# A change to a kernel

A Trainium2 kernel in Tile for eight cores. Each change is traced through the code before it is run; then its result is given, and at the end why.

## The inputs

From the reference program:

~~~python
D_MODEL = 2048
BATCH = 1
SEQ = 512
DEPTH = 1
MIX_WIDTH = D_MODEL
CONV_CH = MIX_WIDTH // 2
CONV_GROUPS = 8
CONV_K = 31
GDN_HEAD_DIM = 128
GDN_V_HEADS = (MIX_WIDTH // 2) // GDN_HEAD_DIM
GDN_QK_HEADS = GDN_V_HEADS // 2
GDN_K_WIDTH = GDN_QK_HEADS * GDN_HEAD_DIM
GDN_V_WIDTH = GDN_V_HEADS * GDN_HEAD_DIM
SHORT_CONV_K = 4
CHUNK = 64
D_FF = ((8 * D_MODEL // 3 + 255) // 256) * 256
FFN_CONV_K = 3
EPS = 1e-6
IN_WIDTH = 2 * CONV_CH + 2 * GDN_K_WIDTH + 2 * GDN_V_WIDTH + 2 * GDN_V_HEADS
kernel_name = "hymba_style_conformer_conv_gated_deltanet_convffn"
_drawn_inputs = setup_float32
def setup_float32(seed: int = 0) -> dict:
    key = jax.random.key(0)
    ks = jax.random.split(key, 24)
    L = DEPTH
    def nrm(k, shape, scale):
        return jax.random.normal(k, shape, jnp.float32) * scale
    dt = jnp.exp(jax.random.uniform(ks[10], (L, GDN_V_HEADS), jnp.float32,
                                    np.log(1e-3).astype(np.float32), np.log(1e-1).astype(np.float32)))
    return {
        "x": nrm(ks[0], (BATCH, SEQ, D_MODEL), 1.0),
        "mix_norm_g": 1.0 + nrm(ks[1], (L, D_MODEL), 0.02),
        "w_in": nrm(ks[2], (L, D_MODEL, IN_WIDTH), D_MODEL ** -0.5),
        "conv_dw_w": nrm(ks[3], (L, CONV_K, CONV_CH), CONV_K ** -0.5),
        "conv_dw_b": nrm(ks[4], (L, CONV_CH), 0.02),
        "conv_ln_g": 1.0 + nrm(ks[5], (L, CONV_CH), 0.02),
        "conv_ln_b": nrm(ks[6], (L, CONV_CH), 0.02),
        "conv_pw_w": nrm(ks[7], (L, CONV_CH, CONV_CH), CONV_CH ** -0.5),
        "conv_pw_b": nrm(ks[8], (L, CONV_CH), 0.02),
        "gdn_conv_w": nrm(ks[9], (L, SHORT_CONV_K, 2 * GDN_K_WIDTH + GDN_V_WIDTH), SHORT_CONV_K ** -0.5),
        "gdn_a_log": jnp.log(jax.random.uniform(ks[11], (L, GDN_V_HEADS), jnp.float32, 1.0, 16.0)),
        "gdn_dt_bias": dt + jnp.log(-jnp.expm1(-dt)),
        "gdn_norm_g": 1.0 + nrm(ks[12], (L, GDN_HEAD_DIM), 0.02),
        "w_out": nrm(ks[13], (L, MIX_WIDTH, D_MODEL), MIX_WIDTH ** -0.5),
        "ffn_norm_g": 1.0 + nrm(ks[14], (L, D_MODEL), 0.02),
        "w_up": nrm(ks[15], (L, D_MODEL, 2 * D_FF), D_MODEL ** -0.5),
        "ffn_conv_w": nrm(ks[16], (L, FFN_CONV_K, D_FF), FFN_CONV_K ** -0.5),
        "ffn_conv_b": nrm(ks[17], (L, D_FF), 0.02),
        "w_down": nrm(ks[18], (L, D_FF, D_MODEL), D_FF ** -0.5),
        "final_norm_g": 1.0 + nrm(ks[19], (D_MODEL,), 0.02),
    }
def setup_float32(seed=0):
    import zlib
    import numpy as np
    out = dict(_drawn_inputs(seed))
    spreads = {}
    factors = {'mix_norm_g': 3.407,
     'conv_dw_b': 19.443,
     'conv_ln_g': 44.416,
     'conv_ln_b': 52.816,
     'conv_pw_b': 35.264,
     'gdn_norm_g': 7.378,
     'ffn_norm_g': 11.71,
     'ffn_conv_b': 16.857,
     'final_norm_g': 8.491}
    for name, (base, spread) in spreads.items():
        noise = np.random.default_rng([zlib.crc32(name.encode()), seed]).standard_normal(out[name].shape)
        drawn = base * np.exp(spread * noise) if base else spread * noise
        out[name] = __import__('jax').numpy.asarray(drawn.astype(out[name].dtype))
    for name, factor in factors.items():
        out[name] = (out[name] * factor).astype(out[name].dtype)
    return out
def setup_inputs():
    return {k: jnp.asarray(v).astype(jnp.bfloat16) for k, v in setup_float32(0).items()}
~~~

## The kernel

This version passes the check below. Parts that the changes do not touch are left out, as marked.

~~~python
from concourse import mybir
import concourse.bass as bass
BF = mybir.dt.bfloat16
F32 = mybir.dt.float32
I32 = mybir.dt.int32
ALU = mybir.AluOpType
ACTF = mybir.ActivationFunctionType
GRP = [list(range(8))]
EPS = 1e-6
AX8 = ("core_a", "core_b", "hbm")
def input_shard_spec():
    return {
        "ffn_norm_g": (None, AX8),
        "conv_dw_w": (None, None, AX8),
        "conv_dw_b": (None, AX8),
        "conv_ln_g": (None, AX8),
        "conv_ln_b": (None, AX8),
        "conv_pw_w": (None, None, AX8),
        "conv_pw_b": (None, AX8),
        "w_out": (None, None, AX8),
        "ffn_conv_w": (None, None, AX8),
        "ffn_conv_b": (None, AX8),
        "w_down": (None, AX8, None),
    }
def kernel(tc, ins, outs):
    nc = tc.nc
    out = outs[0]
    PE, DVE, ACT, POOL, SP = nc.tensor, nc.vector, nc.scalar, nc.gpsimd, nc.sync
    with tc.sbuf_pool(name="keep", bufs=1) as kp, tc.psum_pool(name="ps", bufs=1) as pp:
        mix_cm = tc.sbuf_pool(name="mix", bufs=1)
        mp = mix_cm.__enter__()
        def T(shape, dt=BF, name=None, pool=None, tag=None, bufs=None):
            kw = {}
            if tag is not None:
                kw["tag"] = tag
            if bufs is not None:
                kw["bufs"] = bufs
            return (pool or mp).tile(shape, dt, name=name, **kw)
        def PS(shape, dt=F32, name=None, tag="ps", bufs=4):
            return pp.tile(shape, dt, name=name, tag=tag, bufs=bufs)
        def sync_dep(inst, on, why):
            tc.add_manual_dep(inst.ins, on.ins.name, mybir.DependencyInfo(mybir.DependencyClass.Sync, mybir.DependencyReason.DATA),
                              reason=why)
# ... lines 44 to 59 left out
        def xs(t, c):
            return x2[c // 2][:, t, c % 2, :]
        def ld_w(dst, off, rows=slice(0, 2048)):
            return SP.dma_start(out=dst, in_=win[rows, off].rearrange("(k p) c -> p k c", p=128))
        def rsqrt(dst, src, scale):
            n = dst.shape[0]
            ACT.activation(dst, src, ACTF.Ln, scale=scale, bias=epst[0:n])
            ACT.activation(dst, dst, ACTF.Exp, scale=-0.5)
        xg = T([128, 16, 512], name="xg")
        class Proj:
            def __init__(self, w, s, nm, tk=slice(0, 512)):
                self.w, self.s, self.nm, self.tk, self.p = w, s, nm, tk, None
            def go(self, k0, k1):
                if self.p is None:
                    self.p = PS([128, self.tk.stop - self.tk.start], name=f"pj{self.nm}", tag="acc")
                for k in range(k0, k1):
                    PE.matmul(self.p[:], self.w[:, k, self.s, :], xg[:, k, self.tk], start=(k == 0), stop=(k == 15))
# ... lines 77 to 137 left out
            def lm(ls):
                for l in ls:
                    DVE.tensor_scalar(tmpm[:, l % 4, :], yl[:], float(1 << l), -1.0, ALU.is_ge, ALU.mult)
                for l in ls:
                    DVE.scalar_tensor_tensor(lmask[:, l, :], yl[:], float(2 << l), tmpm[:, l % 4, :], ALU.is_lt, ALU.mult)
            def squares(c, ts=(0, 1, 2, 3)):
                for t in ts:
                    if t % 2 == 0 or (t, c) == (3, 3):
                        junk = T([128, 512], name=f"junk{c}{t}", tag="SQ", bufs=2)
                        DVE.scalar_tensor_tensor(junk[:], xs(t, c), 1.0, xs(t, c), ALU.mult, ALU.mult, accum_out=ss[:, t, c:c + 1])
                    else:
                        junk = T([128, 512], name=f"junk{c}{t}", tag="SG", bufs=2)
                        ACT.activation(junk[:], xs(t, c), ACTF.Square, accum_out=ss[:, t, c:c + 1])
# ... lines 151 to 155 left out
            def row_rstd():
                DVE.tensor_reduce(sst[:], ss[:], mybir.AxisListType.X, ALU.add)
                rsqrt(rst[:], sst[:], 1.0 / 2048)
                for c in range(4):
                    DVE.tensor_scalar(dgt[:, c, :], identf[:], rst[:, c:c + 1], None, ALU.mult)
            def row_bcast():
                for c in range(4):
                    PE.matmul(psr[:, c * 128:(c + 1) * 128], onesf[:], dgt[:, c, :], start=True, stop=True)
# ... lines 164 to 252 left out
        wo = [T([128, 8, 256], name=f"wo{i}", pool=kp, tag=f"xgh1{i}") for i in range(2)]
        def load_wo():
            for i in range(2):
                SP.dma_start(out=wo[1 - i][:], in_=ins["w_out"][0, 1024 - 1024 * i:2048 - 1024 * i, :].rearrange(
                    "(k p) c -> p k c", p=128))
        ENG = {mybir.EngineType.PE, mybir.EngineType.Activation, mybir.EngineType.DVE}
        man = tc.manual_schedule(engines=ENG)
        man.__enter__()
        def clampy(src, nm, n=512):
            y = T([128, n], name=f"y{nm}", tag="YC", bufs=2)
            DVE.tensor_scalar(y[:], src, -43.0, None, ALU.max)
            return y
        def sig1(y, nm, n=512):
            e = T([128, n], F32, name=f"e{nm}", tag="f32", bufs=5)
            ACT.activation(e[:], y[:], ACTF.Exp, scale=-1.0)
            return e
        def sig2(e):
            ACT.activation(e[:], e[:], ACTF.Ln, bias=1.0)
        def sig3(e, nm, n=512):
            g = T([128, n], name=f"g{nm}", tag="SG", bufs=2)
            ACT.activation(g[:], e[:], ACTF.Exp, scale=-1.0)
            return g
        def sigm(y, nm, n=512):
            e = sig1(y, nm, n)
            sig2(e)
            return sig3(e, nm, n)
        def scaled(i, nm):
            buf = T([128, 515], name=f"cb{nm}")
            DVE.memset(buf[:, 0:3], 0.0)
            return buf, [lambda h=h: DVE.tensor_tensor(
                buf[:, 3 + 256 * h:259 + 256 * h], kq8[h][:, bass.ds(hpv * 2 + i, 1), :].rearrange("p o f -> p (o f)"),
                rsb[:, 256 * h:256 * h + 256], ALU.mult) for h in range(2)]
        def scaled_ps(psrc, nm):
            buf = T([128, 515], name=f"cb{nm}")
            DVE.memset(buf[:, 0:3], 0.0)
            DVE.tensor_tensor(buf[:, 3:515], psrc[:], rsb[:], ALU.mult)
            return buf
        def short_conv(buf, d0, nm, t0=0, n=512):
            pc = PS([128, n], name=f"pc{nm}")
            for j in range(4):
                PE.matmul(pc[:], dgs[:, d0 + j, :], buf[:, t0 + j:t0 + j + n], start=(j == 0), stop=(j == 3))
            return pc
        pv = Proj(wvz, 0, "v")
        pz = [Proj(wvz, 1, f"z{h}", slice(256 * h, 256 * h + 256)) for h in range(2)]
        row_bcast()
        for h in range(2):
# ... lines 299 to 375 left out
        V = {}
        def ag_in():
            V["ag"] = T([128, 512], name="ag", tag="A2")
            DVE.tensor_tensor(V["ag"][:], pg.p[:], rsb[:], ALU.mult)
            V["yag"] = clampy(V["ag"][:], "a")
        def facs():
            fac = T([128, 4, 4], F32, name="fac")
            DVE.tensor_copy(fac[:, 0, :], lnb[:])
            DVE.tensor_copy(fac[:, 3, :], pgr[:, :, 127])
            DVE.tensor_tensor(fac[:, 1, :], lnb[:], gc[:], ALU.add)
            DVE.tensor_tensor(fac[:, 2, :], fac[:, 3, :], gc[:], ALU.subtract)
            V["ef"] = T([128, 4, 4], F32, name="ef")
            ACT.activation(V["ef"][:], fac[:], ACTF.Exp)
            V["dmn"] = T([128, 4, 128], F32, name="dmn", tag="dmn")
            DVE.tensor_scalar(V["dmn"][:], dif[:], 0.0, None, ALU.min)
        def eg_():
            V["eg"] = T([128, 4, 128], name="eg")
            ACT.activation(V["eg"][:], pgr[:], ACTF.Exp)
# ... lines 394 to 400 left out
        def level_mask(l, h):
            cs = slice(2 * h, 2 * h + 2)
            (DVE if l < 3 else POOL).tensor_tensor(nl[:, l, cs], lb[:, cs], lmask[:, l, :].unsqueeze(1).to_broadcast([128, 2, 128]), ALU.mult)
# ... lines 404 to 426 left out
        def later(fn, cost=0.0):
            fill.append((cost, fn))
        def F(us):
            while fill and us > 0:
                cost, fn = fill.pop(0)
                fn()
                us -= cost
            while fill and fill[0][0] == 0.0:
                fill.pop(0)[1]()
        def mm(pj, k0, k1):
            for k in range(k0, k1):
                later(lambda k=k: pj.go(k, k + 1), 0.263 * (pj.tk.stop - pj.tk.start) / 512)
        def sig_steps(key, y, n=512):
            def a():
                V["e" + key] = sig1(y(), key, n)
            def b():
                sig2(V["e" + key])
            def c():
                V["g" + key] = sig3(V["e" + key], key, n)
            return a, b, c
        def ub_in():
            av = T([128, 512], name="av", tag="A1")
            DVE.tensor_tensor(av[:], pa.p[:], rsb[:], ALU.mult)
            ub = T([128, 542], name="ub")
            DVE.memset(ub[:, 0:30], 0.0)
            DVE.tensor_tensor(ub[:, 30:542], V["ga"][:], av[:], ALU.mult)
            V["ub"] = ub
        def dT_():
            V["dT"] = T([128, 4, 128], name="dT")
            ACT.activation(V["dT"][:], V["dmn"][:], ACTF.Exp)
            DVE.tensor_tensor(V["dT"][:], V["dT"][:], minc[:].unsqueeze(1).to_broadcast([128, 4, 128]), ALU.mult)
        def dgs_v():
            for i in range(8, 12):
                DVE.tensor_scalar(dgs[:, i, :], identb[:], prmA[:, i:i + 1], None, ALU.mult)
        prm = T([128, 5], F32, name="prm")
        cb = T([128, 1], F32, name="cb")
        def col(i):
            return prm[:, i:i + 1]
        def conv_par():
            pstb = PS([128, 5], BF, name="pstb")
            PE.transpose(pstb[:], prmb[:], identb[0:5, 0:5])
            DVE.tensor_copy(prm[:], pstb[:])
            dwb = T([128, 1], name="dwb")
            DVE.tensor_copy(dwb[:], pstb[:, 0:1])
            V["dwb"] = dwb
        def conv_par2():
            dwb = V["dwb"]
            pcb = PS([128, 1], name="pcb")
            PE.matmul(pcb[:], cmat[:], dwb[:], start=True, stop=True)
            DVE.tensor_copy(cb[:], pcb[:])
        pus = {}
        def conv_mm(h, j):
            if j == 0:
                pus[h] = PS([128, 256], name=f"pu{h}", tag="acc")
            PE.matmul(pus[h][:], dgw[:, j, :], V["ub"][:, j + 256 * h:j + 256 * h + 256], start=(j == 0), stop=(j == 30))
        def gather(dst, src, stream, pat="R p f -> S p R f"):
            with tc.collective(replica_groups=GRP, shared_outs=[dst], sems=1, stream=stream) as cc:
                inc = cc.remote_dma_broadcast_einops(dst, src, remote_sem=cc.sems[0], repeat=pat)
                cc.wait_inc(cc.sems[0], inc, acquire=[dst])
# ... lines 486 to 488 left out
        def tail(h):
            W = {}
            def s1():
                W["sq"] = T([128, 256], name=f"sqc{h}", tag="SQ", bufs=2)
                ACT.activation(W["sq"][:], pus[h][:], ACTF.Square, bias=cb[:])
            def s2():
                pvr = PS([128, 256], name=f"pvr{h}")
                PE.matmul(pvr[:], onesm[:], W["sq"][:], start=True, stop=True)
                W["rl"] = T([128, 256], F32, name=f"rl{h}", tag="f32", bufs=5)
                rsqrt(W["rl"][:], pvr[:], 1.0)
            def s3(mid=None):
                un = T([128, 256], F32, name=f"un{h}", tag="f32", bufs=5)
                DVE.scalar_tensor_tensor(un[:], pus[h][:], cb[:], W["rl"][:], ALU.add, ALU.mult)
                if mid:
                    mid()
                DVE.tensor_scalar(un[:], un[:], col(1), col(2), ALU.mult, ALU.add)
                W["un"] = un
                W["y"] = clampy(un[:], f"u{h}", 256)
            def s4(*mids):
                e = sig1(W["y"], f"u{h}", 256)
                if mids:
                    mids[0]()
                sig2(e)
                if mids:
                    mids[1]()
                W["g"] = sig3(e, f"u{h}", 256)
            def s5():
                um = T([128, 256], name=f"umine{h}")
                DVE.tensor_tensor(um[:], W["un"][:], W["g"][:], ALU.mult)
                gather(uall[:, :, h * 256:(h + 1) * 256], um[:], f"u{h}")
            return s1, s2, s3, s4, s5
        pps = {}
        def pointwise(h, k0=0, k1=8):
            tk = slice(h * 256, (h + 1) * 256)
            if k0 == 0:
                pps[h] = PS([128, 256], name=f"pp{h}", tag="acc")
            pp_ = pps[h]
            for k in range(k0, k1):
                PE.matmul(pp_[:], wpw[:, k, :], uall[:, k, tk], start=(k == 0), stop=(k == 7))
            if k1 < 8:
                return
            am = T([128, 256], name=f"amine{h}")
            ACT.activation(am[:], pp_[:], ACTF.Identity, bias=col(3))
            gather(aall[:, :, tk], am[:], f"a{h}")
        def kt():
            pkt = PS([128, 4, 128], BF, name="pkt")
            for c in range(4):
                PE.transpose(pkt[:, c, :], kn[:, c, :], identb[:])
            kT = T([128, 4, 128], name="kT", tag="YC", bufs=2)
            ACT.copy(kT[:], pkt[:])
            V["kbg"] = T([128, 4, 128], name="kbg")
            V["kd"] = T([128, 4, 128], name="kd")
            for nm, i in (("kbg", 1), ("kd", 2)):
                POOL.tensor_tensor(V[nm][:], kT[:], V["ef"][:, i, :].unsqueeze(2).to_broadcast([128, 4, 128]), ALU.mult)
        def v1():
            V["vb0"] = scaled_ps(pv.p, "v")
        def v4():
            pvt = PS([128, 4, 128], BF, name="pvt")
            for c in range(4):
                PE.transpose(pvt[:, c, :], V["vs"][:, c * 128:(c + 1) * 128], identb[:])
            V["vb"] = T([128, 4, 128], name="vb")
            for c in range(4):
                DVE.tensor_scalar(V["vb"][:, c, :], pvt[:, c, :], V["ef"][:, 0, c:c + 1], None, ALU.mult)
        def conv_steps(key, buf, d0):
            def one(j):
                if j == 0:
                    V["pc" + key] = PS([128, 512], name=f"pc{key}")
                PE.matmul(V["pc" + key][:], dgs[:, d0 + j, :], buf()[:, j:j + 512], start=(j == 0), stop=(j == 3))
                if j == 3:
                    V["y" + key] = clampy(V["pc" + key][:], key)
            return [(lambda j=j: one(j), 0.263) for j in range(4)]
        def v3():
            V["vs"] = T([128, 512], name="sv")
            DVE.tensor_tensor(V["vs"][:], V["pcv"][:], V["gv"][:], ALU.mult)
        def q3():
            V["qs"] = T([128, 512], name="sq")
            DVE.tensor_tensor(V["qs"][:], V["pcq"][:], V["gq"][:], ALU.mult)
            V["sqq"] = T([128, 512], name="sqq", tag="SQ", bufs=2)
            DVE.tensor_tensor(V["sqq"][:], V["qs"][:], V["qs"][:], ALU.mult)
        def q4():
            pn = PS([128, 512], name="pnq")
            PE.matmul(pn[:], onesb[:, 0:128], V["sqq"][:], start=True, stop=True)
            r = T([128, 512], F32, name="rq", tag="f32", bufs=5)
            rsqrt(r[:], pn[:], 1.0)
            V["qn"] = T([128, 4, 128], name="qn")
            DVE.scalar_tensor_tensor(V["qn"][:].rearrange("p c f -> p (c f)"), V["qs"][:], 128.0 ** -0.5, r[:], ALU.mult, ALU.mult)
        def q5():
            pqk = PS([128, 4, 128], name="pqk")
            for c in range(4):
                PE.matmul(pqk[:, c, :], kn[:, c, :], V["qn"][:, c, :], start=True, stop=True)
            V["pqk"] = pqk
            V["qk"] = T([128, 4, 128], name="qk")
            V["qg"] = T([128, 4, 128], name="qg")
            POOL.tensor_tensor(V["qg"][:], V["qn"][:], V["eg"][:], ALU.mult)
        zs = T([128, 512], name="zs")
        def z1(h):
            tk = slice(h * 256, h * 256 + 256)
            V[f"zz{h}"] = T([128, 256], name=f"zz{h}", tag=f"A{2 - h}")
            DVE.tensor_tensor(V[f"zz{h}"][:], pz[h].p[:], rsb[:, tk], ALU.mult)
            V[f"yz{h}"] = clampy(V[f"zz{h}"][:], f"z{h}", 256)
        z3 = [sig_steps(f"z{h}", lambda h=h: V[f"yz{h}"], 256) for h in range(2)]
        def z2(h):
            DVE.tensor_tensor(zs[:, h * 256:h * 256 + 256], V[f"zz{h}"][:], V[f"gz{h}"][:], ALU.mult)
        t0, t1 = tail(0), tail(1)
        def cm(h, j0, j1):
            for j in range(j0, j1):
                later(lambda j=j: conv_mm(h, j), 0.131)
        prf = T([128, 26], F32, name="prf", pool=kp)
        gfin = T([128, 256], name="gfin", pool=kp)
        selb = T([128, 2, 32], name="selb", pool=kp)
        bsum = T([128, 128], F32, name="bsum", pool=kp)
        def ffn_par():
            pst3 = PS([128, 26], BF, name="pst3")
            PE.transpose(pst3[:], prm3[:], identb[0:26, 0:26])
            DVE.tensor_copy(prf[:], pst3[:])
        def ffn_sel():
            selq = T([128, 128], name="selq")
            xm = T([128, 128], I32, name="xm", tag="YC", bufs=2)
            DVE.tensor_scalar(xm[:], ii[:], 112, None, ALU.bitwise_and)
            DVE.scalar_tensor_tensor(selq[:], jj[:], 16.0, xm[:], ALU.mult, ALU.is_equal)
            V["selq"] = selq
        def tail_sel():
            xm2 = T([128, 128], I32, name="xm2", tag="YC", bufs=2)
            DVE.tensor_scalar(xm2[:], xo[:], 15, None, ALU.bitwise_and)
            DVE.tensor_scalar(bsum[:], xm2[:], 0.0, None, ALU.is_equal)
            xm3 = T([128, 32], I32, name="xm3")
            DVE.tensor_scalar(xm3[:], jj[:, 0:32], 15, None, ALU.bitwise_and)
            for q in range(2):
                DVE.scalar_tensor_tensor(selb[:, q, :], ii[:, 0:32], -16.0 * q, xm3[:], ALU.add, ALU.is_equal)
        def ffn_par2():
            selq = V["selq"]
            pgf = PS([128, 256], name="pgf")
            PE.matmul(pgf[:], selq[0:8, :], g8[:], start=True, stop=True)
            ACT.copy(gfin[:], pgf[:])
        x1g, ssr, xres, p1s, xbs = [], [], [], {}, []
        def wo_1(h, m, k0, k1):
            tk = slice(h * 256, (h + 1) * 256)
            w, src = (wo[1], oall) if h == 0 else (wo[0], aall)
            if k0 < 0:
                p1s[h, m] = PS([128, 256], name=f"p1{h}{m}", tag="acc")
                for t in range(2):
                    PE.matmul(p1s[h, m][:, t * 128:(t + 1) * 128], xr[:, 2 * h + t, m * 128:(m + 1) * 128], identb[:],
                              start=(t == 0), stop=False, skip_group_check=True)
            for k in range(max(k0, 0), k1):
                PE.matmul(p1s[h, m][:], w[:, k, m * 128:(m + 1) * 128], src[:, k, tk], start=False, stop=False,
                          skip_group_check=True)
        def send(dst, src, stream, pat):
            with tc.collective(replica_groups=GRP, shared_outs=[dst], sems=1, stream=stream) as cc:
                inc = cc.remote_dma_broadcast_einops(dst, src, remote_sem=cc.sems[0], repeat=pat)
                cc.wait_inc(cc.sems[0], inc, acquire=[dst])
        def wo_2(h):
            tk = slice(h * 256, (h + 1) * 256)
            w, src = (wo[0], aall) if h == 0 else (wo[1], oall)
            xb = T([128, 2, 256], name=f"xb{h}", pool=kp)
            xgm = T([128, 2, 256], name=f"xgm{h}", pool=kp)
            sqx = T([128, 2, 256], name=f"sqx{h}", tag="SQ", bufs=2)
            xgh = [T([128, 8, 256], name=f"xgh{h}{m}", pool=kp, tag=f"xgh{h}{m}") for m in range(2)]
            ssm = T([1, 256], F32, name=f"ssm{h}", pool=kp)
            ssh = T([8, 256], F32, name=f"ssh{h}", pool=kp)
            pss = PS([1, 256], name=f"pss{h}")
            xbs.append(xb)
            x1g.append(xgh)
            ssr.append(ssh)
            for m in range(2):
                p1 = p1s[h, m]
                for k in range(8):
                    PE.matmul(p1[:], w[:, k, m * 128:(m + 1) * 128], src[:, k, tk], start=False,
                              stop=(k == 7), skip_group_check=True)
                if m == 0:
                    DVE.tensor_scalar(xgm[:, m, :], p1[:], prf[:, m:m + 1], None, ALU.mult)
                else:
                    ACT.activation(xgm[:, m, :], p1[:], ACTF.Copy, scale=prf[:, m:m + 1])
                send(xgh[m][:], xgm[:, m, :], f"x{h}{m}", "R p t -> S p R t")
            for m in range(2):
                ACT.activation(sqx[:, m, :], p1s[h, m][:], ACTF.Square)
                V["gate"] = DVE.tensor_copy(xb[:, m, :], p1s[h, m][:])
            def rest():
                for m in range(2):
                    PE.matmul(pss[:], onesb[:, 0:1], sqx[:, m, :], start=(m == 0), stop=(m == 1))
                DVE.tensor_copy(ssm[:], pss[:])
                send(ssh[:], ssm[:], f"x{h}0", "R p t -> S (R p) t")
            return rest
        pgus = {}
        def up_mm(h, m, halves=(0, 1)):
            def xk(k):
                return x1g[h][k % 2][:, k // 2, :]
            ks = list(range(0, 16, 2)) + list(range(1, 16, 2))
            if m < 5:
                if (h, m) not in pgus:
                    pgus[h, m] = PS([128, 2, 256], name=f"pgu{h}{m}", tag="acc")
                pgu = pgus[h, m]
                for half in halves:
                    for s in range(2):
                        for k in ks[8 * half:8 * half + 8]:
                            PE.matmul(pgu[:, s, :], wup[:, k, s, m * 128:m * 128 + 128], xk(k),
                                      start=(s == 0 and k == 0), stop=(k == 15), skip_group_check=True)
            else:
                pgu = PS([128, 256], name=f"pgu{h}{m}", tag="acc")
                for k in ks:
                    PE.matmul(pgu[:], wupt[:, k].rearrange("p s f -> p (s f)"), xk(k), start=(k == 0), stop=(k == 15))
            pgus[(h, m)] = pgu
        def put(*items):
            for it in items:
                if callable(it):
                    later(it)
                elif callable(it[0]):
                    later(*it)
                elif it[0] is conv_in:
                    cm(*it[1:])
                else:
                    mm(*it)
        conv_in = object()
        a3, q3s, v3s = (sig_steps("a", lambda: V["yag"]), sig_steps("q", lambda: V["yq"]), sig_steps("v", lambda: V["yv"]))
        CV = conv_in
        put((pv, 8, 14), (pv, 14, 16), v1, a3[0], dgs_v, (conv_par, 0.1), a3[1],
            lambda: lm((4, 5, 6)), (conv_par2, 0.05), a3[2], *conv_steps("q", lambda: qb, 4), q3s[0], q3s[1], *conv_steps("v", lambda: V["vb0"], 8), v3s[0],
            (pa, 10, 12), q3s[2], (pa, 12, 16), v3s[1], ub_in, q3, v3s[2], (kt, 0.27), (pz[0], 0, 8), v3, (q4, 0.27), (pz[0], 8, 12), (CV, 0, 0, 8), dT_,
            (v4, 0.27), (CV, 0, 8, 31), (pz[0], 12, 16), t0[0], load_wo, (CV, 1, 0, 2), t0[1], (CV, 1, 2, 6), t0[2], lambda: z1(0), (CV, 1, 6, 8), ffn_sel)
        for l in range(1, 7):
            m2, tn2, tt2 = [], [], []
            for h in range(2):
                pm = PS([128, 2, 128], name=f"pm{l}{h}")
                for c in range(2):
                    PE.matmul(pm[:, c, :], nl[:, l, 2 * h + c, :], tt[h][:, c, :], start=True, stop=True)
                m = T([128, 2, 128], name=f"m2{l}{h}", tag=f"m2{h}", bufs=2)
                ACT.copy(m[:], pm[:])
                m2.append(m)
            if l < 6:
                for h in range(2):
                    level_mask(l + 1, h)
            F(0.8)
            for h in range(2):
                p = PS([128, 2, 128], name=f"pt{l}{h}")
                for c in range(2):
                    PE.matmul(p[:, c, :], tn[h][:, c, :], m2[h][:, c, :], start=True, stop=(h == 0))
                    if h == 1:
                        PE.matmul(p[:, c, :], identb[:], tt[h][:, c, :], start=False, stop=True)
                t_ = T([128, 2, 128], name=f"tt{l}{h}", tag=f"tt{h}", bufs=2)
                if h == 0:
                    DVE.tensor_tensor(t_[:], p[:], tt[h][:], ALU.add)
                else:
                    ACT.copy(t_[:], p[:])
                tt2.append(t_)
                if l < 6:
                    p = PS([128, 2, 128], name=f"pq{l}{h}")
                    for c in range(2):
                        PE.matmul(p[:, c, :], m2[h][:, c, :], tn[h][:, c, :], start=True, stop=True)
                    t_ = T([128, 2, 128], name=f"tn{l}{h}", tag=f"tn{h}", bufs=2)
                    DVE.tensor_tensor(t_[:], p[:], tn[h][:], ALU.add)
                    tn2.append(t_)
            F(0.6)
            tt = tt2
            tn = tn2
        def tts(c):
            return tt[c // 2][:, c % 2, :]
        while "vb" not in V or "qn" not in V:
            F(0.1)
        F(1.25)
        man2 = tc.manual_schedule(engines=ENG)
        man2.__enter__()
        ef, kbg, kd, vb = (V[n] for n in ("ef", "kbg", "kd", "vb"))
        def conv1(j0, j1):
            for j in range(j0, j1):
                conv_mm(1, j)
        pw_ = PS([128, 4, 128], name="pw_")
        for c in range(1, 3):
            PE.matmul(pw_[:, c, :], tts(c), kbg[:, c, :], start=True, stop=True)
        pwT = PS([128, 4, 128], name="pwT")
        for c in range(1, 4):
            PE.matmul(pwT[:, c, :], kbg[:, c, :], tts(c), start=True, stop=True)
        pu2 = PS([128, 4, 128], name="pu2")
        uu = T([128, 4, 128], name="uu")
        for c in range(3):
            PE.matmul(pu2[:, c, :], tts(c), vb[:, c, :], start=True, stop=True)
        wt = T([128, 4, 128], name="wt")
        ACT.copy(wt[:, 1:3], pw_[:, 1:3])
        ACT.copy(uu[:, 0:3], pu2[:, 0:3])
        q5()
        qk, qg = V["qk"], V["qg"]
        DVE.tensor_tensor(qk[:], V["pqk"][:], V["dT"][:], ALU.mult)
        F(0.4)
        pA = PS([128, 3, 128], name="pA", tag="acc")
        for c in range(1, 3):
            PE.matmul(pA[:, c, :], wt[:, c, :], kd[:, c, :], start=True, stop=True)
        nwT = T([128, 4, 128], name="nwT")
        ACT.activation(nwT[:, 1:4], pwT[:, 1:4], ACTF.Copy, scale=-1.0)
        aT = T([128, 3, 128], name="aT")
        for c in range(1, 3):
            DVE.scalar_tensor_tensor(aT[:, c, :], identf[:], ef[:, 3, c:c + 1], pA[:, c, :], ALU.mult, ALU.subtract)
        F(0.5)
        st = T([128, 4, 128], name="st")
        pvn = [PS([128, 2, 128], name=f"pvn{h}") for h in range(2)]
        po = [PS([128, 2, 128], name=f"po{h}") for h in range(2)]
        vn = [T([128, 2, 128], name=f"vn{h}") for h in range(2)]
        def vnew(c):
            PE.matmul(pvn[c // 2][:, c % 2, :], tts(c), vb[:, c, :], start=True, stop=(c == 0))
            if c > 0:
                PE.matmul(pvn[c // 2][:, c % 2, :], nwT[:, c, :], st[:, c, :], start=False, stop=True)
        def outp(c):
            PE.matmul(po[c // 2][:, c % 2, :], vn[c // 2][:, c % 2, :], qk[:, c, :], start=True, stop=(c == 0))
            if c > 0:
                PE.matmul(po[c // 2][:, c % 2, :], st[:, c, :], qg[:, c, :], start=False, stop=True)
        O = [{}, {}]
        def nrm_a(h):
            O[h]["sq"] = T([128, 256], name=f"osq{h}", tag="SQ", bufs=2)
            ACT.activation(O[h]["sq"][:], po[h][:].rearrange("p c f -> p (c f)"), ACTF.Square)
        def nrm_b(h):
            O[h]["pos"] = PS([128, 256], name=f"pos{h}")
            PE.matmul(O[h]["pos"][:], onesm[:], O[h]["sq"][:], start=True, stop=True)
        def nrm_c1(h):
            O[h]["ro"] = T([128, 256], F32, name=f"ro{h}", tag="f32", bufs=5)
            ACT.activation(O[h]["ro"][:], O[h]["pos"][:], ACTF.Ln, bias=epst[:])
        def nrm_c2(h):
            ACT.activation(O[h]["ro"][:], O[h]["ro"][:], ACTF.Exp, scale=-0.5)
        def nrm_c(h):
            nrm_c1(h)
            nrm_c2(h)
        def nrm_d(h):
            tk = slice(h * 256, (h + 1) * 256)
            rz = T([128, 256], F32, name=f"rz{h}", tag="f32", bufs=5)
            DVE.scalar_tensor_tensor(rz[:], O[h]["ro"][:], col(4), zs[:, tk], ALU.mult, ALU.mult)
            om = T([128, 256], name=f"omine{h}")
            DVE.tensor_tensor(om[:], po[h][:].rearrange("p c f -> p (c f)"), rz[:], ALU.mult)
            gather(oall[:, :, tk], om[:], f"o{h}")
        def state(c):
            pS = PS([128, 128], name=f"pS{c}")
            PE.matmul(pS[:], kd[:, c, :], uu[:, c, :], start=True, stop=(c == 0))
            if c > 0:
                PE.matmul(pS[:], aT[:, c, :], st[:, c, :], start=False, stop=True)
            DVE.tensor_copy(st[:, c + 1, :], pS[:])
        state(0)
        vnew(0)
        F(0.5)
        state(1)
        vnew(1)
        ACT.copy(vn[0][:], pvn[0][:])
        F(0.4)
        state(2)
        outp(0)
        outp(1)
        nrm_a(0)
        F(1000.0)
        z3[0][0]()
        t0[3](z3[0][1], lambda: None)
        t0[4]()
        z3[0][2]()
        z2(0)
        conv1(8, 12)
        pz[1].go(0, 4)
        conv1(12, 18)
        nrm_b(0)
        conv1(18, 22)
        vnew(2)
        vnew(3)
        nrm_c1(0)
        nrm_c2(0)
        ACT.copy(vn[1][:], pvn[1][:])
        nrm_d(0)
        conv1(22, 31)
        t1[0]()
        pz[1].go(4, 8)
        pointwise(0)
        t1[1]()
        ffn_par()
        wo_1(0, 0, -1, 0)
        outp(2)
        outp(3)
        nrm_a(1)
        ffn_par2()
        wo_1(0, 1, -1, 0)
        nrm_b(1)
        nrm_c(1)
        t1[2]()
        t1[3]()
        t1[4]()
        wo_1(0, 0, 0, 8)
        wo_1(0, 1, 0, 8)
        rest0 = wo_2(0)
        pz[1].go(8, 16)
        z1(1)
        for f in z3[1]:
            f()
        pointwise(1)
        rest0()
        z2(1)
        nrm_d(1)
        tail_sel()
        up_mm(0, 0)
        wo_1(1, 0, -1, 8)
        wo_1(1, 1, -1, 8)
        wo_2(1)()
        man2.__exit__(None, None, None)
        mix_cm.__exit__(None, None, None)
        late_cm = tc.sbuf_pool(name="late", bufs=1, reuse_waits="tile")
        lp = late_cm.__enter__()
        act = T([128, 6, 512], name="act", pool=lp)
        gus = [T([128, 2, 514], name=f"gu{m}", pool=lp) for m in range(6)]
        for m in range(6):
            DVE.memset(gus[m][:, 0, 0:2], 0.0)
        DVE.memset(act[64:128, 5, :], 0.0)
        rs2 = []
        def rstd2(h):
            pr2 = PS([128, 256], name=f"pr2{h}")
            PE.matmul(pr2[:], onesf[0:8, :], ssr[h][:], start=True, stop=True)
            r2 = T([128, 256], F32, name=f"r2{h}", pool=lp)
            rsqrt(r2[:], pr2[:], 1.0 / 2048)
            rs2.append(r2)
        def up(h, m):
            if (h, m) not in pgus:
                up_mm(h, m)
            up_a(h, m)
            up_b(h, m)
        acts = {}
        def up_a(h, m):
            M = 128 if m < 5 else 64
            gu = gus[m]
            o = h * 256
            pgu = pgus[(h, m)]
            if m == 0:
                rstd2(h)
            if m < 5:
                DVE.tensor_tensor(gu[:, :, 2 + o:258 + o], pgu[:], rs2[h][:].unsqueeze(1).to_broadcast([128, 2, 256]), ALU.mult)
            else:
                for s in range(2):
                    ps_ = slice(64 * s, 64 * s + 64)
                    DVE.tensor_tensor(gu[0:64, s, 2 + o:258 + o], pgu[ps_, :], rs2[h][ps_, :], ALU.mult)
            if m < 5:
                ws = [prf[0:M, 2 + 5 * w + m:3 + 5 * w + m] for w in range(3)]
                bb = prf[0:M, 17 + m:18 + m]
            else:
                ws = [prf[0:M, 22 + w:23 + w] for w in range(3)]
                bb = prf[0:M, 25:26]
            c1 = T([128, 256], name=f"c1{h}{m}", pool=lp, tag="c1", bufs=2)
            c2 = T([128, 256], name=f"c2{h}{m}", pool=lp, tag="c2", bufs=2)
            DVE.tensor_scalar(c1[0:M], gu[0:M, 0, o:o + 256], ws[0], bb, ALU.mult, ALU.add)
            DVE.scalar_tensor_tensor(c2[0:M], gu[0:M, 0, o + 1:o + 257], ws[1], c1[0:M], ALU.mult, ALU.add)
            c3 = T([128, 256], name=f"c3{h}{m}", pool=lp, tag="c3", bufs=2)
            DVE.scalar_tensor_tensor(c3[0:M], gu[0:M, 0, o + 2:o + 258], ws[2], c2[0:M], ALU.mult, ALU.add)
            e = T([128, 256], F32, name=f"fe{h}{m}", pool=lp, tag="fe", bufs=2)
            c5 = T([128, 256], name=f"c5{h}{m}", pool=lp, tag="c5", bufs=2)
            DVE.tensor_scalar(c5[0:M], c3[0:M], -43.0, None, ALU.max)
            ACT.activation(e[0:M], c5[0:M], ACTF.Exp, scale=-1.0)
            ACT.activation(e[0:M], e[0:M], ACTF.Ln, bias=1.0)
            sl = T([128, 256], name=f"sl{h}{m}", pool=lp, tag="sl", bufs=2)
            ACT.activation(sl[0:M], e[0:M], ACTF.Exp, scale=-1.0)
            c4 = T([128, 256], name=f"c4{h}{m}", pool=lp, tag="c4", bufs=2)
            DVE.tensor_tensor(c4[0:M], c3[0:M], gu[0:M, 1, 2 + o:258 + o], ALU.mult)
            acts[h, m] = sl, c4
        def up_b(h, m):
            M = 128 if m < 5 else 64
            sl, c4 = acts[h, m]
            DVE.tensor_tensor(act[0:M, m, h * 256:h * 256 + 256], sl[0:M], c4[0:M], ALU.mult)
        parts, rows, O2 = {}, {}, {}
        pds = {}
        def down_mm(t, ccs=range(4), ks=range(6)):
            if t not in parts:
                parts[t] = T([128, 2048], name=f"part{t}", pool=lp, tag="part", bufs=2)
            part = parts[t]
            for cc4 in ccs:
                cs = slice(cc4 * 512, (cc4 + 1) * 512)
                if t == 3 and cc4 == 3:
                    for i in range(2):
                        c0 = 1536 + 256 * i
                        pd = PS([128, 256], name=f"pd3{3 + i}", tag="acc")
                        for k in range(6):
                            PE.matmul(pd[:], act[:, k, 384:512], wdn[:, k, c0:c0 + 256], start=(k == 0), stop=(k == 5))
                        (DVE.tensor_copy if i == 0 else ACT.copy)(part[:, c0:c0 + 256], pd[:])
                    continue
                if 0 in ks:
                    pds[t, cc4] = PS([128, 512], name=f"pd{t}{cc4}", tag="acc")
                pd = pds[t, cc4]
                for k in ks:
                    PE.matmul(pd[:], act[:, k, t * 128:(t + 1) * 128], wdn[:, k, cs], start=(k == 0), stop=(k == 5))
                if 5 not in ks:
                    continue
                if cc4 < 3:
                    ACT.copy(part[:, cs], pd[:]) if cc4 % 2 == 0 else DVE.tensor_copy(part[:, cs], pd[:])
                else:
                    ACT.copy(part[:, 1536:1792], pd[:, 0:256])
                    DVE.tensor_copy(part[:, 1792:2048], pd[:, 256:512])
        def down(t):
            down_mm(t)
            reduce_rows(t)
        def reduce_rows(t):
            part = parts[t]
            red = T([128, 256], name=f"red{t}", pool=lp)
            with tc.collective(replica_groups=GRP, shared_outs=[red[:]], shared_ins=[part[:]], sems=1, stream=f"s{t}") as cc:
                inc = cc.remote_dma_broadcast_einops(red[:], part[:], remote_sem=cc.sems[0],
                                                     reduce="R (S j) (q f) -> S (q j) f", sizes=dict(q=8), op=ALU.add)
                cc.wait_inc(cc.sems[0], inc, acquire=[red[:]], acquire_for_writing=[part[:]])
            rows[t] = red
        def swap(t, q0, q1):
            tile = T([16 * q1, 8, 256] if q0 == 0 else [128, q1 - q0, 256], name=f"r8{t}{q0}", pool=lp)
            dst = tile[:]
            src = parts[t][:, 256 * q0:256 * q1]
            with tc.collective(replica_groups=GRP, shared_outs=[dst], sems=1, stream=f"s{t}{q0}") as cc:
                inc = cc.remote_dma_broadcast_einops(dst, src, remote_sem=cc.sems[0],
                                                     rearrange="R (S j) (q f) -> S (q j) R f" if q0 == 0 else
                                                     "R (S j) (q f) -> S (R j) q f", sizes=dict(q=q1 - q0))
                cc.wait_inc(cc.sems[0], inc, acquire=[dst])
            rows.setdefault(t, []).append(tile)
        def fin_a(t):
            sy = T([128, 1], F32, name=f"sy{t}", pool=lp, tag="sy", bufs=2)
            jk = T([128, 256], name=f"jk{t}", pool=lp, tag="jk", bufs=2)
            if t < 3:
                y = T([128, 256], F32, name=f"y{t}", pool=lp, tag="y", bufs=2)
                DVE.tensor_tensor(y[:], rows[t][:], xres[t // 2][:, t % 2, :], ALU.add)
            else:
                y = PS([128, 256], name=f"y{t}", tag="acc")
                PE.matmul(y[:], identb[:], xres[t // 2][:, t % 2, :], start=True, stop=False, skip_group_check=True)
                for r_ in range(8):
                    PE.matmul(y[0:96, :], identb[0:96, 0:96], rows[t][0][:, r_, :], start=False, stop=(r_ == 7), skip_group_check=True)
                for q in range(2):
                    PE.matmul(y[96:128, :], selb[:, q, :], rows[t][1][:, q, :], start=False, stop=(q == 1), skip_group_check=True)
            if t == 3:
                V["fo3"] = T([128, 256], name="fo3", pool=lp)
                DVE.tensor_tensor(V["fo3"][:], y[:], gfin[:], ALU.mult)
            ACT.activation(jk[:], y[:], ACTF.Square, accum_out=sy[:])
            O2[t] = [y, sy]
        def fin_b(t):
            pf = PS([128, 1], name=f"pf{t}")
            PE.matmul(pf[:], bsum[:], O2[t][1][:], start=True, stop=True)
            rf = T([128, 1], F32, name=f"rf{t}", pool=lp, tag="rf", bufs=2)
            rsqrt(rf[:], pf[:], 1.0 / 2048)
            yg = T([128, 256], F32, name=f"yg{t}", pool=lp, tag="yg", bufs=2)
            DVE.tensor_tensor(yg[:], O2[t][0][:], gfin[:], ALU.mult)
            O2[t] = yg, rf
        held = []
        def fin_c(t):
            yg, rf = O2[t]
            fo = T([128, 256], name=f"fo{t}", pool=lp)
            V["fo"] = DVE.tensor_scalar(fo[:], yg[:], rf[:], None, ALU.mult)
            ev = T([128, 2048], name=f"ev{t}", pool=lp)
            n = 8 if t < 3 else 4
            for q in range(0, 8, n):
                dst = ev[:, 256 * q:256 * (q + n)]
                with tc.collective(replica_groups=GRP, shared_outs=[dst], sems=1, stream=f"f{t}{q}") as cc:
                    inc = cc.remote_dma_broadcast_einops(dst, fo[16 * q:16 * (q + n), :], remote_sem=cc.sems[0],
                                                         repeat="R (q j) f -> S (R j) (q f)", sizes=dict(q=n))
                    cc.wait_inc(cc.sems[0], inc, acquire=[dst])
                held.append((out[0, t * 128:(t + 1) * 128, 256 * q:256 * (q + n)], dst))
            while held and t != 2:
                o_, i_ = held.pop(0)
                SP.dma_start(out=o_, in_=i_)
        def fin_last():
            t = 3
            fin_a(t)
            y, sy = O2[t]
            fo = V["fo3"]
            ev = T([128, 2048], name=f"ev{t}", pool=lp)
            for q in (0, 4):
                gather_cols(ev[:, 256 * q:256 * q + 1024], fo[16 * q:16 * q + 64, :], f"f{t}{q}", 4)
            pf = PS([128, 1], name=f"pf{t}")
            PE.matmul(pf[:], bsum[:], sy[:], start=True, stop=True)
            rf = T([128, 1], F32, name=f"rf{t}", pool=lp, tag="rf", bufs=2)
            rf_i = ACT.activation(rf[:], pf[:], ACTF.Ln, scale=1.0 / 2048, bias=epst[:])
            ACT.activation(rf[:], rf[:], ACTF.Exp, scale=-0.5)
            for o_, i_ in held:
                sync_dep(SP.dma_start(out=o_, in_=i_), rf_i, "the last exchanges go first")
            rt = T([128, 1], F32, name="rt", pool=lp)
            send(rt[:], rf[0:16, :], "rt", "R j o -> S (R j) o")
            eo = T([128, 2048], name="eo", pool=lp)
            for q in (0, 4):
                cs = slice(256 * q, 256 * q + 1024)
                DVE.tensor_scalar(eo[:, cs], ev[:, cs], rt[:], None, ALU.mult)
                SP.dma_start(out=out[0, t * 128:(t + 1) * 128, cs], in_=eo[:, cs])
        def gather_cols(dst, src, stream, n):
            with tc.collective(replica_groups=GRP, shared_outs=[dst], sems=1, stream=stream) as cc:
                inc = cc.remote_dma_broadcast_einops(dst, src, remote_sem=cc.sems[0],
                                                     repeat="R (q j) f -> S (R j) (q f)", sizes=dict(q=n))
                cc.wait_inc(cc.sems[0], inc, acquire=[dst])
        def final(t):
            fin_a(t)
            fin_b(t)
            fin_c(t)
# ... lines 1064 to 1067 left out
        tc.add_manual_dep(wt_i.ins, V["gate"].ins.name, mybir.DependencyInfo(mybir.DependencyClass.NoSync, mybir.DependencyReason.DATA),
# ... lines 1069 to 1134 left out
~~~

## The check

Each version is built for the chip and then run in the instruction-level simulator with its race detector on. The run must end, and the outputs must be finite and agree with the reference within bounds. A version can fail by a data race, a semaphore race, a deadlock, NaN or inf, wrong values, a read of memory that it has not written, or a refusal by the build. The simulator fills memory that was never written with NaN and refuses most reads of bytes that still belong to an earlier tile. Tile gives a tile its slot at its first write; tiles of one tag take their slots in the order in which the code first writes them, while other ready work may be reordered; a deadlock over slots is found when the kernel is built.

## Change 1, to the kernel above

~~~diff
--- before.py
+++ after.py
@@ -703,7 +703,7 @@
         put((pv, 8, 14), (pv, 14, 16), v1, a3[0], dgs_v, (conv_par, 0.1), a3[1],
             lambda: lm((4, 5, 6)), (conv_par2, 0.05), a3[2], *conv_steps("q", lambda: qb, 4), q3s[0], q3s[1], *conv_steps("v", lambda: V["vb0"], 8), v3s[0],
             (pa, 10, 12), q3s[2], (pa, 12, 16), v3s[1], ub_in, q3, v3s[2], (kt, 0.27), (pz[0], 0, 8), v3, (q4, 0.27), (pz[0], 8, 12), (CV, 0, 0, 8), dT_,
-            (v4, 0.27), (CV, 0, 8, 31), (pz[0], 12, 16), t0[0], load_wo, (CV, 1, 0, 2), t0[1], (CV, 1, 2, 6), t0[2], lambda: z1(0), (CV, 1, 6, 8), ffn_sel)
+            (v4, 0.27), (CV, 0, 8, 31), t0[0], (pz[0], 12, 16), load_wo, t0[1], (CV, 1, 0, 6), t0[2], lambda: z1(0), (CV, 1, 6, 8))
         for l in range(1, 7):
             m2, tn2, tt2 = [], [], []
             for h in range(2):
@@ -743,7 +743,7 @@
             return tt[c // 2][:, c % 2, :]
         while "vb" not in V or "qn" not in V:
             F(0.1)
-        F(1.25)
+        F(2.2)
         man2 = tc.manual_schedule(engines=ENG)
         man2.__enter__()
         ef, kbg, kd, vb = (V[n] for n in ("ef", "kbg", "kd", "vb"))
@@ -827,16 +827,16 @@
         outp(0)
         outp(1)
         nrm_a(0)
+        F(0.5)
+        nrm_b(0)
         F(1000.0)
-        z3[0][0]()
-        t0[3](z3[0][1], lambda: None)
+        t0[3](z3[0][0], z3[0][1])
         t0[4]()
         z3[0][2]()
         z2(0)
         conv1(8, 12)
         pz[1].go(0, 4)
         conv1(12, 18)
-        nrm_b(0)
         conv1(18, 22)
         vnew(2)
         vnew(3)
@@ -850,6 +850,7 @@
         pointwise(0)
         t1[1]()
         ffn_par()
+        ffn_sel()
         wo_1(0, 0, -1, 0)
         outp(2)
         outp(3)
~~~

### Trace

1. Hunks.
   - Fill list: `t0[0]` moves ahead of `(pz[0], 12, 16)`; taps 0 to 5 of the second convolution follow `t0[1]`; `ffn_sel` leaves the list. Touches tags SQ, ps, acc, f32, YC.
   - `F(1.25)` becomes `F(2.2)`: more fill is placed before the state chain.
   - `F(0.5)` and `nrm_b(0)` follow `nrm_a(0)`; the old `nrm_b(0)` goes. Touches `pos0` (ps) and `osq0` (SQ).
   - `t0[3](z3[0][0], z3[0][1])`: `eu0` is now first written before `ez0` (f32).
   - `ffn_sel()` follows `ffn_par()`: `xm` (YC), `selq`.

2. Coverage of the taps. Half 0 still gets 0..7 and 8..30 before `t0[0]`, so `pus[0]` has its `stop` at j=30 before Square reads it. Half 1 gets 0..5, then 6..7, then `conv1(8, 12)`, `(12, 18)`, `(18, 22)`, `(22, 31)`: each tap once. `pz[0]` ends at k=15 before `z1(0)`.

3. Where the fill lands. With `v4` popped last, `F(2.2)` takes 17 taps of 0.131: j=8..24. `F(0.4)` takes 25..28. The `F(0.5)` after `aT` takes 29, 30, `t0[0]`, and pz 12, 13. The one after `vnew(0)` takes pz 14, 15, `load_wo`, `t0[1]`, and half-1 taps 0, 1. The `F(0.4)` after the `vn0` copy takes taps 2..5, then `t0[2]` and `z1(0)`. The new `F(0.5)` takes taps 6, 7, leaving `F(1000.0)` empty. An overshoot in the level loop only shifts these forward in the same list order.

4. Does the acc tag (four slots) jam? `pz0` and `pu0` are live when `pA` begins; `pv` and `pa` were read by `v1` and `ub_in`. `pu1` makes four with `pA`. Then `pz1` at `pz[1].go(0, 4)` needs one free: `un0` has read `pu0`, `zz0` has read `pz0`, and `aT` has read `pA`, all queued earlier. If the fill runs ahead and `pu1` precedes `pA`, it is the same four tiles.

5. Does the ps tag jam? First writes: `pw_`, `pwT`, `pu2`, `pqk`, `pS0`, `pvn0`, `pvr0`, `pS1`, `pS2`, `po0`, `pos0`, `pvn1`. `pS0` to `pS1` follow the reads by `wt`, `nwT`, `uu` and `qk`. `pvr0` is read by the Ln in `t0[1]`, whose only PE producer is already issued; `pvn0` by `ACT.copy(vn[0][:], pvn[0][:])`; `pS2` by the copy to `st[:, 3]`. At `pos0` the tiles with later readers are `po0` (until `om0`) and `pos0` (until `nrm_c1(0)`); `pvn1` makes three. Even with `pvr0` still held there are four. No wait points backwards.

6. Does `nrm_b(0)` read an unfinished `osq0`, or does its slot collide? `nrm_a(0)` writes it on ACT just before, and Tile orders the tracked read. SQ order is `sqq`, `sqc0`, `osq0`: `osq0` reuses the slot of `sqq`, read by the matmul in `q4`. `sqc1` then follows `sqc0`, read by `pvr0`. If `t0[0]` came after `nrm_a(0)`, the slots would merely trade places.

7. Sigmoid interleave: `sig1(eu0)`, then `ez0` written, `sig2(eu0)`, `sig2(ez0)`, `sig3` gives `gu0`; `t0[4]`; `z3[0][2]` gives `gz0`; `z2(0)`. `V["yz0"]` exists because `z1(0)` was popped at the latest in `F(1000.0)`. f32 has `rl0`, `un0`, `eu0`, `ez0`, `ro0`: five tiles, with `rl0` done at the first `un0` write, so `rz0` gets a slot. SG holds `gu0` and `gz0`, each read right after by DVE.

8. `ffn_sel` late. YC first writes: `yu0`, `yz0`, `xm`, `yu1`, `yz1`. `xm` waits for the `eu0` Exp to read `yu0`, which is queued on ACT long before. `yu1` waits on the `ez0` read, likewise earlier. `yz1` waits on the DVE read of `xm` for `selq`. `V["selq"]` is set before `ffn_par2()` takes it, and Tile orders that matmul after the write.

9. Could `ii` or `jj` be gone? Their allocation is left out, but `tail_sel` reads both later, at `jj[:, 0:32]` and `ii[:, 0:32]`, so they remain live through the new place. The int32 bit operations keep their engine and operands.

10. Is any DVE queue head stuck? Before `xm` stands the `prf` copy, needing `pst3` from PE, itself behind `pvr1`, which needs `sqc1` from ACT. ACT's `sqc1` follows `ro0` and `vn1`, fed by `pos0` and `vnew(3)`, all earlier on PE. `gather` calls keep their order u0, o0, a0, and PE meets `pointwise(0)` after u0 is sent. No cycle results.

11. Weighing: the arithmetic is the same and only order changes. The riskiest new access is the early `pos0` held across `vnew(2)`; `nrm_c1(0)`, which frees it, needs only that matmul, and a fourth ps slot suffices. The forecast is a pass, with the left-out lines as the remaining doubt.

Verdict before the run: it passes the check (chance of passing: 88 in 100).

### Result

The version passed the check.

## Why change 1 passed

A near version deadlocked:

~~~text
concourse.bass_interp.DeadlockException: Deadlock detected!
Tile xm_1134 (needed by I-1135, InstTensorScalarPtr from kernel.py::607) is waiting for a slot of tag 'YC' of pool 'mix' (bufs=2); all of that tag's slots are held by yu0_1125, yz0_1129.
If the tiles on a line above must be live at the same time, raise bufs= for their tag or give some of them another tag.
Core 0, ins I-1136, InstTensorScalarPtr from kernel.py::608 deadlocked waiting for instruction I-1135, InstTensorScalarPtr from kernel.py::607 to complete in instruction I-1136
[cut]
~~~

From that version to this one:

~~~diff
--- before.py
+++ after.py
@@ -704,5 +704,5 @@
             lambda: lm((4, 5, 6)), (conv_par2, 0.05), a3[2], *conv_steps("q", lambda: qb, 4), q3s[0], q3s[1], *conv_steps("v", lambda: V["vb0"], 8), v3s[0],
             (pa, 10, 12), q3s[2], (pa, 12, 16), v3s[1], ub_in, q3, v3s[2], (kt, 0.27), (pz[0], 0, 8), v3, (q4, 0.27), (pz[0], 8, 12), (CV, 0, 0, 8), dT_,
-            (v4, 0.27), (CV, 0, 8, 31), t0[0], (pz[0], 12, 16), load_wo, t0[1], (CV, 1, 0, 6), t0[2], lambda: z1(0), (CV, 1, 6, 8), ffn_sel)
+            (v4, 0.27), (CV, 0, 8, 31), t0[0], (pz[0], 12, 16), load_wo, t0[1], (CV, 1, 0, 6), t0[2], lambda: z1(0), (CV, 1, 6, 8))
         for l in range(1, 7):
             m2, tn2, tt2 = [], [], []
@@ -851,4 +851,5 @@
         t1[1]()
         ffn_par()
+        ffn_sel()
         wo_1(0, 0, -1, 0)
         outp(2)
~~~

The place most likely to break is the two-slot YC tag. The near version had `ffn_sel` at the end of the fill list. Summing the printed costs, with the list empty before `put`, `F(2.2)` ends with `t0[0]`. The `F(0.5)` after `vnew(0)` then empties the list, so `ffn_sel` falls there, before `state(1)`.

Its `xm` then needs a slot while `yu0` and `yz0` hold both, as the message prints. The rest of the cycle is likely, since the message shows only DVE:
- `yu0` is freed by the Exp in `t0[3]`, which stands behind `nrm_a(0)` on ACT.
- `nrm_a(0)` needs `outp(1)`, queued on PE behind `state(2)`.
- `state(2)` reads `st[:, 2, :]`, copied on DVE by `state(1)`, behind `xm`.

Here `ffn_sel()` follows `ffn_par()`. By then the DVE copies for the state chain and the `t0[3]` Exp are queued earlier, and that Exp needs nothing DVE does after `xm`. `V["selq"]` is still set before `ffn_par2()`. The deciding rule comes from the message and code: a third tile of a two-slot tag waits until one of the two tiles holding the slots is released, and the engines listed in `manual_schedule(engines=ENG)` follow code order inside it.

On a chip. No chip run of this version is shown, and a pass in the simulator leaves that open.

The trace in hindsight. The forecast was right. Step 8 decided it: the Exp reading `yu0` is queued before `xm` at the new place.

Step 3 is false: "`F(2.2)` takes 17 taps of 0.131: j=8..24". By the costs, the level loop already takes `v4` and taps 8 to 13, so `F(2.2)` takes 14 to 30 and then `t0[0]`. `F(0.4)` takes pz 12 to 15, `load_wo` and `t0[1]`; the two `F(0.5)` take half-1 taps 0 to 3, then 4 to 7 with `t0[2]` and `z1(0)`. "The new `F(0.5)` takes taps 6, 7" is false: it is empty.

Step 5 is false in its order "`pS0`, `pvn0`, `pvr0`": `pvr0` comes first.

Step 11 misjudges "The riskiest new access": `pos0` was already held across `vnew(2)` before the change, and the near version broke at the YC tag instead.

The count assumes an empty list before `put`; its creation is left out. The pass settles the slot doubts.

To carry over. When fill budgets grow, recount where each zero-cost item lands, and check that a new tile of a full tag is not queued ahead of DVE work that the freeing ACT read depends on.
